# A change to a kernel

A Trainium2 kernel in raw Bass. Each change is traced through the code before it is run; then its result is given, and at the end why.

## The inputs

From the reference program:

~~~python
D_MODEL = 1024
BATCH = 1
SEQ = 1024
DEPTH = 1
CHUNK = 64
Q_BLOCK = 128
EPS = 1e-6
DA_HEADS = 4
DA_HEAD_DIM = 64
DA_V_DIM = 2 * DA_HEAD_DIM
DA_QK = DA_HEADS * 2 * DA_HEAD_DIM
DA_WIDTH = DA_HEADS * DA_V_DIM
GDN_HEADS = 4
GDN_K_DIM = 128
GDN_V_DIM = 128
GDN_QK = GDN_HEADS * GDN_K_DIM
GDN_WIDTH = GDN_HEADS * GDN_V_DIM
CONV_WIDTH = 4
N_BRANCHES = 2
D_IN = 2 * DA_QK + 2 * DA_WIDTH + 2 * GDN_QK + 2 * GDN_WIDTH + 2 * GDN_HEADS + N_BRANCHES * D_MODEL
kernel_name = "hybrid_diffattn_gdn_gated_merge"
_drawn_inputs = setup_inputs
def setup_inputs(seed: int = 0) -> dict:
    key = jax.random.key(seed)
    ks = jax.random.split(key, 16)
    f32 = jnp.float32
    x = jax.random.normal(ks[0], (BATCH, SEQ, D_MODEL), f32)
    norm_w = 1.0 + 0.02 * jax.random.normal(ks[1], (DEPTH, D_MODEL), f32)
    w_in = jax.random.normal(ks[2], (DEPTH, D_MODEL, D_IN), f32) * D_MODEL ** -0.5
    da_q_gain = 1.0 + 0.02 * jax.random.normal(ks[3], (DEPTH, DA_HEAD_DIM), f32)
    da_k_gain = 1.0 + 0.02 * jax.random.normal(ks[4], (DEPTH, DA_HEAD_DIM), f32)
    da_lambda = 0.1 * jax.random.normal(ks[5], (DEPTH, 4, DA_HEAD_DIM), f32)
    da_out_gain = 1.0 + 0.02 * jax.random.normal(ks[6], (DEPTH, DA_V_DIM), f32)
    gdn_conv_w = jax.random.normal(ks[7], (DEPTH, CONV_WIDTH, 2 * GDN_QK + GDN_WIDTH), f32) * CONV_WIDTH ** -0.5
    gdn_a_log = jnp.log(jax.random.uniform(ks[8], (DEPTH, GDN_HEADS), f32, 1.0, 16.0))
    dt = jnp.exp(jax.random.uniform(ks[9], (DEPTH, GDN_HEADS), f32, math.log(1e-3), math.log(1e-1)))
    gdn_dt_bias = dt + jnp.log(-jnp.expm1(-dt))
    gdn_norm_w = 1.0 + 0.02 * jax.random.normal(ks[10], (DEPTH, GDN_V_DIM), f32)
    w_up_da = jax.random.normal(ks[11], (DEPTH, DA_WIDTH, D_MODEL), f32) * DA_WIDTH ** -0.5
    w_up_gdn = jax.random.normal(ks[12], (DEPTH, GDN_WIDTH, D_MODEL), f32) * GDN_WIDTH ** -0.5
    w_out = jax.random.normal(ks[13], (DEPTH, D_MODEL, D_MODEL), f32) * D_MODEL ** -0.5
    return {"x": x, "norm_w": norm_w, "w_in": w_in, "da_q_gain": da_q_gain,
            "da_k_gain": da_k_gain, "da_lambda": da_lambda, "da_out_gain": da_out_gain,
            "gdn_conv_w": gdn_conv_w, "gdn_a_log": gdn_a_log, "gdn_dt_bias": gdn_dt_bias,
            "gdn_norm_w": gdn_norm_w, "w_up_da": w_up_da, "w_up_gdn": w_up_gdn, "w_out": w_out}
def setup_inputs(seed=0):
    import zlib
    import numpy as np
    out = dict(_drawn_inputs(seed))
    spreads = {}
    factors = {'norm_w': 3.653,
     'da_q_gain': 8.0,
     'da_k_gain': 8.0,
     'da_lambda': 3.821,
     'da_out_gain': 8.0,
     'gdn_norm_w': 8.0}
    for name, (base, spread) in spreads.items():
        noise = np.random.default_rng([zlib.crc32(name.encode()), seed]).standard_normal(out[name].shape)
        drawn = base * np.exp(spread * noise) if base else spread * noise
        out[name] = __import__('jax').numpy.asarray(drawn.astype(out[name].dtype))
    for name, factor in factors.items():
        out[name] = (out[name] * factor).astype(out[name].dtype)
    return out
~~~

## The kernel

This version passes the check below. Parts that the changes do not touch are left out, as marked.

~~~python
import math
from contextlib import ExitStack
import concourse.bass as bass
from concourse import mybir
F32 = mybir.dt.float32
F32R = mybir.dt.float32r
ALU = mybir.AluOpType
ACT = mybir.ActivationFunctionType
AX = mybir.AxisListType
P = 128
SEQ, DM = 1024, 1024
NT = SEQ // P
NK = DM // P
HALF = 512
CHUNK = 64
HEADS = 4
HD = 128
SUB = 64
# ... lines 19 to 28 left out
LEVELS = 3
NEG = -1.0e30
class Signal:
    def __init__(self, sem, per=1, lead=0):
        self.sem, self.per, self.lead = sem, per, lead
    def at(self, step, k=None):
        return step * self.per + (self.lead + (self.per if k is None else k))
def hybrid_block(nc, x, norm_w, w_in, da_q_gain, da_k_gain, da_lambda, da_out_gain, conv_w,
                 gdn_a_log, gdn_dt_bias, gdn_norm_w, w_up_da, w_up_gdn, w_out, out):
    ctx = ExitStack()
    with ctx:
        def sig(name, per=1, lead=0):
            return Signal(ctx.enter_context(nc.semaphore(name)), per, lead)
        def sb(scope, name, shape, dt=F32):
            return scope.enter_context(nc.sbuf_tensor(name, shape, dt))
# ... lines 44 to 54 left out
        ident = sb(ctx, "ident", [P, P])
        tri = sb(ctx, "tri", [P, P])
        all_ones = sb(ctx, "all_ones", [P, P])
        vec_rows = sb(ctx, "vec_rows", [64, P])
        vec = sb(ctx, "vec", [P, 64])
        half_conv = sb(ctx, "half_conv", [P, 12, TAPS])
        gain_b = sb(ctx, "gain_b", [P, 1])
        gain_a = sb(ctx, "gain_a", [P, 1])
        gain_qk = sb(ctx, "gain_qk", [P, 1])
        neg_lam = sb(ctx, "neg_lam", [P, 1])
        mask_lhs = sb(ctx, "mask_lhs", [P, P])
        neg_rows = sb(ctx, "neg_rows", [P, CHUNK])
        ones1 = sb(ctx, "ones1", [P, 1])
        token_scalars = sb(ctx, "token_scalars", [P, 8, NT, HEADS])
        a_dt = sb(ctx, "a_dt", [P, 2, HEADS])
        neg_half = sb(ctx, "neg_half", [P, 64])
        lam_rows = sb(ctx, "lam_rows", [P, 4, SUB])
        lam_junk = sb(ctx, "lam_junk", [P, SUB])
        lam_s = sb(ctx, "lam_s", [P, 4])
# ... lines 74 to 84 stand in the diff
        S = sb(scope_ab, "S", [P, HEADS, P])
        masks = sb(scope_ab, "masks", [P, 2, P])
        mask_neg = sb(scope_ab, "mask_neg", [P, P])
        unit = sb(scope_ab, "unit", [P, BLK])
        neg_unit = sb(scope_ab, "neg_unit", [P, 1])
        block_of = sb(scope_ab, "block_of", [P, N_BLK])
        even_odd = sb(scope_ab, "even_odd", [P, 2])
        scope = ExitStack()
        pre = sb(scope, "pre", [P, TAPS - 1 + SEQ])
        acc = sb(scope, "acc", [P, SEQ])
        th = sb(scope, "th", [P, SEQ])
        cw = sb(scope, "cw", [P, TAPS])
        ab_rows = sb(scope, "ab_rows", [8, SEQ])
        ab = sb(scope, "ab", [P, NT, 8])
        qk_st = sb(scope, "qk_st", [P, 2, 8, P])
# ... lines 100 to 105 left out
        scope = ExitStack()
# ... lines 107 to 110 left out
        at = sb(scope, "at", [P, 2, HEADS, P])
# ... lines 112 to 136 left out
        scope = ExitStack()
# ... lines 138 to 144 left out
        k_tok = sb(scope, "k_tok", [P, NT, 2, SUB])
# ... lines 146 to 159 left out
        scope = ExitStack()
# ... lines 161 to 165 left out
        scope = ExitStack()
        x_res = sb(scope, "x_res", [P, NT, DM])
        out_sb = sb(scope, "out_sb", [P, NT, DM])
        scope.close()
        m32 = zv[:, 0:8, :]
        vec_loaded = sig("vec_loaded")
        lam_loaded = sig("lam_loaded")
        ab_loaded = sig("ab_loaded")
        x_loaded = [sig(f"x_loaded{b}", 16) for b in range(NT)]
        consts_ready = sig("consts_ready")
        vec_T = sig("vec_T")
        vec_ready = sig("vec_ready")
        lam_sums = sig("lam_sums")
        lam_exp = sig("lam_exp")
        lam_ready = sig("lam_ready")
        row_sq_dve = sig("row_sq_dve")
# ... lines 182 to 188 stand in the diff
        w_loaded = [sig(f"w_loaded{b}", 16) for b in range(2)]
        w_hi_ready = sig("w_hi_ready")
        w_lo_ready = sig("w_lo_ready", lead=2)
        w_used = sig("w_used", lead=2)
        proj_half0 = sig("proj_half0")
        proj_out = sig("proj_out", 2, lead=2)
        conv_w_ready = sig("conv_w_ready")
        conv_acc = sig("conv_acc", TAPS, lead=TAPS)
        conv_th = sig("conv_th", lead=1)
        conv_done = sig("conv_done", lead=1)
        z_th_ready = sig("z_th_ready")
        z_silu = sig("z_silu", lead=1)
        ab_T = sig("ab_T")
        a2_dve = sig("a2_dve")
        a2_act = sig("a2_act")
# ... lines 204 to 289 left out
        m_hi_ready = sig("m_hi_ready")
        m_lo_ready = sig("m_lo_ready")
        x_res_loaded = sig("x_res_loaded", 16 * NT)
        out_mm = sig("out_mm", NT - 1)
        out_sum = sig("out_sum", NT, lead=NT)
        stored = sig("stored", 16)
        G_AB, G_ZB, G_FILL = 12, 13, 17
        G_QK = G_FILL + 2 * NT - 1
        G_C = G_QK + 2
        LAST_TILES = 3
        G_END = G_C + 4 * (HEADS - 1) + LAST_TILES
        PAIR_D = G_END
        PAIR_E = PAIR_D + NK
        passed = sig("passed")
        def settle(eng):
# ... lines 305 to 311 stand in the diff
        B_AT = {"state": 0, "products": 5, "v_new": 8, "update": 14, "X": 52, "Y4": 57, "X4": 62, "V4": 66, "out": 66,
                "Y5": 70, "X5": 75, "V5": 79, "Y6": 83, "V6": 87}
        def b_place(t, what):
            if t < 0:
                return 0 if what == "products" else B_AT[what] + B_FIRST - B_STEPS
            if t == NT - 1 and what == "out":
                return B_FIRST + t * B_STEPS + B_AT["X"]
            return B_FIRST + t * B_STEPS + B_AT[what]
        def b_events():
            events = []
            for g in range(B_TILES):
                events += [(48 * g + 24, "split", g, 0), (48 * g + 36, "take", g, 0),
                           (48 * g + 48, "take", g, 1), (48 * g + 48, "split", g, 1)]
            return events
        C_START, C_TILE = (24, 16, 8), (6, 5, 4, 3)
# ... lines 327 to 350 left out
        VEC_ROWS = [(0, conv_w[0].rearrange("w (c p) -> (w c) p", p=P)), (48, norm_w[0].rearrange("(k p) -> k p", p=P)),
                    (56, gdn_norm_w), (57, da_out_gain), (58, da_q_gain), (59, da_k_gain)]
# ... lines 353 to 361 left out
        def h_bank(n):
            return n if n < NK else (2 + n - NK if n < NK + 6 else n - NK - 4)
# ... lines 364 to 372 left out
        g_dram_rows = g_dram.ap().rearrange("t h n -> (t h) n")
        gate_b_flat = gate_b[:, :, :].rearrange("p n s -> p (n s)")
        block = ctx.enter_context(nc.Block())
        @block.sync
        def _(sp):
            def load_slab(pair, b, src):
                sp.wait_ge(w_lo_ready.sem, w_lo_ready.at(pair * 2 + (b - 2)))
                settle(sp)
                dst = w_raw[:, b, :]
                if len(src.shape) == 3:
                    dst = dst.rearrange("p (k n) -> p k n", k=src.shape[1])
                sp.dma_start(dst, src).then_inc(w_loaded[b].sem, 16)
            def load_tile(pair, col):
                for b in range(2):
                    load_slab(pair, b, w_in_k[:, 4 * b:4 * b + 4, bass.ds(col, P)])
# ... lines 388 to 398 stand in the diff
            sp.dma_start(a_dt[:, 1, :], gdn_dt_bias.broadcast_to([P, HEADS])).then_inc(ab_loaded.sem, 16)
            with sp.Fori(1, 12) as j:
                load_tile(j, j * P + COL_QB)
            load_tile(G_AB, COL_AB)
            with sp.Fori(0, HEADS) as j:
                load_tile(j + G_ZB, j * P + (COL_QB + 3 * WIDTH))
            def store_gate(t):
                sp.wait_ge(proj_out.sem, proj_out.at(t * 2 + (G_FILL + 1)))
                settle(sp)
                sp.dma_start(gate_dram_flat[bass.ds(t * P, P), :], gate_st[:, :]).then_inc(gate_stored.sem, 16)
            load_tile(G_FILL, COL_VA)
            load_tile(G_FILL + 1, COL_GATE)
            with sp.Fori(1, NT - 1) as t:
                load_tile(t * 2 + G_FILL, t * P + COL_VA)
                store_gate(t - 1)
# ... lines 414 to 418 left out
            with sp.Fori(1, HEADS) as h:
                load_tile(h * 4 + (G_C - 4), h * P + COL_QA)
                load_tile(h * 4 + (G_C - 3), h * P + COL_KA)
                for i in range(2):
                    load_tile(h * 4 + (G_C - 2 + i), h * P + (COL_GATE + DM + (HEADS * i - 1) * P))
            for i in range(2):
                load_tile(G_C + 4 * (HEADS - 1) + i, COL_GATE + DM + (HEADS * i + HEADS - 1) * P)
# ... lines 426 to 429 left out
            def load_gate(j, b):
                sp.wait_ge(gate_stored.sem, gate_stored.at(NT - 2))
                sp.wait_ge(c_y.sem, c_y.at(HEADS * NT - 1))
                sp.wait_ge(d_gated.sem, d_gated.at(j * 2 + (b - 2)))
                settle(sp)
                sp.dma_start(gate_a[:, b, :], gate_dram_flat[bass.ds((j * 2 + b) * P, P), :]).then_inc(gate_loaded[b].sem, 16)
            with sp.Fori(0, NK // 2 - 1) as j:
# ... lines 437 to 442 left out
            for c in range(2):
                for k in range(NK):
                    load_slab(PAIR_E + c * NK // 2 + k // 2, k % 2, w_out_k[:, k, c * HALF:(c + 1) * HALF])
                    for t in {7: [NT - 2, NT - 1]}.get(k, [k - 1] if k else []) if c == 0 else []:
                        sp.wait_ge(w_used.sem, w_used.at(PAIR_E * 2 - 1))
                        sp.wait_ge(d_gated.sem, d_gated.at(NK - 1))
                        sp.dma_start(x_res[:, t, :], x_t[:, t, :]).then_inc(x_res_loaded.sem, 16)
                    if c == 1:
                        sp.wait_ge(out_sum.sem, out_sum.at(0, k + 1))
                        sp.dma_start(out_t[:, k, 0:HALF], out_sb[:, k, 0:HALF]).then_inc(stored.sem, 16)
            for t in range(NT):
                sp.wait_ge(out_sum.sem, out_sum.at(1, t + 1))
                sp.dma_start(out_t[:, t, HALF:DM], out_sb[:, t, HALF:DM]).then_inc(stored.sem, 16)
            sp.wait_ge(stored.sem, stored.at(2 * NT - 1))
        @block.gpsimd
        def _(pool):
            made = [0]
            def link(ins):
                made[0] += 1
                ins.then_inc(consts_ready.sem, 1)
                pool.wait_ge(consts_ready.sem, made[0])
            pool.sem_inc(w_lo_ready.sem, w_lo_ready.lead)
            pool.sem_inc(qk_pow.sem, qk_pow.lead)
            link(pool.memset(ident[:, :], 0.0))
            link(pool.affine_select(out=ident[:, :], in_=ident[:, :], compare_op=ALU.not_equal, fill=1.0,
# ... lines 468 to 478 left out
            assert made[0] == N_CONSTS
# ... lines 480 to 483 left out
            def row_pow(t):
                pool.wait_ge(row_ms_ready.sem, row_ms_ready.at(t))
                pool.tensor_tensor(row_r[:, t:t + 1], row_ms[:, t:t + 1], neg_half[:, 0:1], ALU.pow)\
                    .then_inc(row_r_ready.sem, 1)
# ... lines 488 to 563 left out
                                       neg_half[:, 0:2 * NT], ALU.pow).then_inc(c_r.sem, 1)
                stream("start", 0)
                stream("start", 1)
                for t in range(NT):
                    stream("scores", t)
                    pool.wait_ge(c_oms.sem, c_oms.at(h * NT + t))
                    pool.tensor_tensor(at_s[:, 4:5], at_s[:, 3:4], neg_half[:, 0:1], ALU.pow).then_inc(c_opow.sem, 1)
                    stream("output", t)
            with pool.Fori(0, HEADS - 1) as h:
                head(h, False)
            head(HEADS - 1, True)
            with pool.Fori(0, NK) as p:
                for b in range(2):
                    split_lo(p + (PAIR_D + 1), b)
            with pool.Fori(0, NK - 1) as p:
                for b in range(2):
# ... lines 580 to 589 stand in the diff
            act.sem_inc(c_pT_sb.sem, c_pT_sb.lead)
            act.sem_inc(c_vtok.sem, c_vtok.lead)
            act.sem_inc(st_sq.sem, st_sq.lead)
            def split_hi(pair, b):
                act.wait_ge(w_loaded[b].sem, w_loaded[b].at(pair))
                act.wait_ge(w_used.sem, w_used.at(pair * 2 + (b - 2)))
# ... lines 596 to 632 stand in the diff
            act.activation(lam_s[:, 2:4], lam_s[:, 0:2], ACT.Exp).then_inc(lam_exp.sem, 1)
            def take_bank(dst, g, pair, half, func=ACT.Copy, scale=1.0):
                if half == 0:
                    act.wait_ge(proj_half0.sem, proj_half0.at(g))
                else:
                    act.wait_ge(w_used.sem, w_used.at(pair * 2 + 1))
                n = dst.shape[0]
                settle(act)
                act.activation(dst, PS[0:n, half, :], func, scale=scale).then_inc(proj_out.sem, 1)
            def conv_tile(g):
                split_hi(g + 1, 0)
                act.wait_ge(conv_acc.sem, conv_acc.at(g - 1))
                for half in range(2):
                    at = TAPS - 1 + half * HALF
                    take_bank(pre[:, at:at + HALF], g, g, half)
# ... lines 648 to 660 left out
            act.activation(log1p[:, 2, :, :], log1p[:, 1, :, :], ACT.Exp, scale=-1.0).then_inc(a2_act.sem, 1)
            act.activation(log1p[:, 7, :, :], ab[:, :, HEADS:2 * HEADS], ACT.Exp, scale=-1.0).then_inc(a2_act.sem, 1)
            def z_tile(j):
                split_hi(j + (G_ZB + 1), 0)
                for half in range(2):
# ... lines 666 to 668 left out
                    act.activation(sq8[:, half, :, :].rearrange("p c d -> p (c d)"), banks(2 + 2 * half), ACT.Square)\
# ... lines 670 to 676 left out
                act.activation(th[:, :], zv_flat[:, bass.ds(j * SEQ, SEQ)], ACT.Tanh, scale=0.5).then_inc(z_th_ready.sem, 1)
# ... lines 678 to 712 left out
            def decay_row(t):
# ... lines 714 to 720 left out
                act.activation(egl[:, t % 2, :], qd[:, :, P - 1], ACT.Copy).then_inc(eg_ready.sem, 1)
                if t + 1 < NT:
                    load_grow(t + 1)
            def take_X(t):
                act.wait_ge(x0_T.sem, x0_T.at(t))
                act.activation(X[:, :, :], bank4(2), ACT.Copy).then_inc(x0_ready.sem, 1)
            def take_Y(t, n):
                act.wait_ge(y_mm.sem, y_mm.at(t, n))
                rows = slice(CHUNK, P) if n == LEVELS else slice(0, P)
                act.activation(Y[rows, :], PS[rows, 3, 0:HEADS * CHUNK], ACT.Copy).then_inc(y_ready.sem, 1)
            def take_V(t, n):
                act.wait_ge(v_mm.sem, v_mm.at(t, n))
                level = 3 + n
                act.activation(halves(V[:, :, :], level, 1), halves(bank4(5), level, 1), ACT.Copy).then_inc(v_ready.sem, 1)
            def take_corner(t):
                act.wait_ge(v_mm.sem, v_mm.at(t, LEVELS))
                act.activation(V[0:CHUNK, :, CHUNK:P], PS[0:CHUNK, 4, 0:HEADS * CHUNK].rearrange("p (h n) -> p h n", h=HEADS),
                               ACT.Copy, scale=-1.0).then_inc(v_ready.sem, 1)
            def scaled_k(t):
# ... lines 740 to 742 left out
                for h in range(HEADS):
                    act.activation(k_tail[:, t % 2, h, :], bank4(2)[:, h, :], ACT.Copy, scale=token_scalars[:, 4, t, h:h + 1])\
                        .then_inc(kv_scaled.sem, 1)
            def scaled_v(t):
# ... lines 747 to 751 left out
                for h in range(HEADS):
                    act.activation(v_in[:, h, :], bank4(3)[:, h, :], ACT.Copy, scale=token_scalars[:, 2, t, h:h + 1])\
                        .then_inc(kv_scaled.sem, 1)
            def take_v_new(t):
# ... lines 756 to 758 left out
                act.activation(v_new[:, :, :], bank4(7), ACT.Copy).then_inc(vnew_ready.sem, 1)
            def out_squares(t):
                act.wait_ge(o_mm.sem, o_mm.at(t))
                for h in range(HEADS):
                    if h == 0 and t > 0:
                        act.wait_ge(on_T.sem, on_T.at(t - 1))
                    act.activation(on_b[:, h, :], bank4(6)[:, h, :], ACT.Square, accum_out=o_ss[:, h:h + 1])\
# ... lines 766 to 804 left out
            def head(h, last):
# ... lines 806 to 820 left out
                for s in (1, 0):
                    act.wait_ge(c_kT1.sem, c_kT1.at(h, 2 - s))
                    act.activation(qk_sq[:, s, :], banks(4 - 2 * s), ACT.Square).then_inc(c_sq.sem, 1)
                act.wait_ge(c_z.sem, h + 1)
                settle(act)
                act.activation(z_th[:, :], zv_flat[:, bass.ds(h * SEQ + 8 * SEQ, SEQ)], ACT.Tanh, scale=0.5)\
# ... lines 827 to 830 left out
                act.activation(v_tok[:, :, :].rearrange("p t d -> p (t d)"), banks(6), ACT.Copy).then_inc(c_vtok.sem, 1)
                act.wait_ge(c_kT2.sem, c_kT2.at(h))
                act.activation(k_hi[:, :], banks(2), ACT.Copy, scale=gain_qk[:, 0:1]).then_inc(c_kT.sem, 1)
                def exps(t):
# ... lines 835 to 838 left out
                    for m in range(2):
                        act.activation(prob[:, m, 0:n], banks(2 + 2 * m)[:, 0:n], ACT.Exp, bias=nm[:, m:m + 1],
                                       scale=r_qk[:, 0, t, m:m + 1], accum_out=l_sum[:, m:m + 1]).then_inc(c_p.sem, 1)
                exps(0)
                stream("start", 1)
                for t in range(NT):
# ... lines 845 to 848 left out
                    act.activation(probT[:, 0:t + 1, :].rearrange("p t d -> p (t d)"), banks(6)[:, 0:n], ACT.Copy)\
# ... lines 850 to 854 left out
                    act.activation(o_junk[:, :], PS[:, 6, 0:P], ACT.Square, accum_out=at_s[:, 0:1]).then_inc(c_oss.sem, 1)
# ... lines 856 to 861 left out
            for i, half, k in Y_ORDER:
                toks = slice(half * HALF, (half + 1) * HALF)
                act.activation(y_hi[:, 4 * i + k, toks], zv[:, (8, 0)[i] + k, toks], ACT.Copy).then_inc(yhi_ready.sem, 1)
            def round_m(n):
                act.wait_ge(d_gated.sem, d_gated.at(n))
                settle(act)
                act.activation(h_hi_flat[:, bass.ds(n * SEQ, SEQ)], zv_flat[:, bass.ds(n * SEQ, SEQ)], ACT.Copy, scale=0.5)\
                    .then_inc(m_hi_ready.sem, 1)
            split_hi(PAIR_D + 1, 0)
            split_hi(PAIR_D + 1, 1)
            with act.Fori(1, NK) as n:
                split_hi(n + (PAIR_D + 1), 0)
                round_m(n - 1)
                split_hi(n + (PAIR_D + 1), 1)
            act.wait_ge(d_gated.sem, d_gated.at(NK - 1))
            act.activation(h_hi[:, NK - 1, :], m32[:, NK - 1, :], ACT.Copy, scale=0.5).then_inc(m_hi_ready.sem, 1)
            with act.Fori(0, NK - 1) as p:
                for b in range(2):
                    split_hi(p + (PAIR_E + 1), b)
        @block.tensor
        def _(pe):
            pe.sem_inc(w_used.sem, w_used.lead)
            for s_ in (c_kT1, c_pT, c_o, st_T):
                pe.sem_inc(s_.sem, s_.lead)
# ... lines 886 to 909 stand in the diff
                yield None
                pe.matmul(dst, w, lo, start=False, stop=False)
                yield None
                mm = pe.matmul(dst, lo_w, hi, start=False, stop=last)
                yield mm
            def projection(g, pair, first=False):
                order = [(0, 0), (1, 0), (0, 1), (1, 1)] if first else [(0, 0), (0, 1), (1, 0), (1, 1)]
                for kh, half in order:
                    pe.wait_ge(w_lo_ready.sem, w_lo_ready.at(pair * 2 + kh))
                    if kh == 0:
                        pe.wait_ge(proj_out.sem, proj_out.at(g - 1, half + 1))
                    for k in range(4):
                        if first:
                            pe.wait_ge(h_lo_ready.sem, h_lo_ready.at(half * NK + 4 * kh + k))
                        cols = slice(k * P, (k + 1) * P)
                        toks = slice(half * HALF, (half + 1) * HALF)
                        steps = three_passes(PS[:, half, :], w_hi[:, kh, cols], w_lo[:, kh, cols],
                                             h_hi[:, 4 * kh + k, toks], h_lo[:, 4 * kh + k, toks],
                                             kh == 0 and k == 0, kh == 1 and k == 3)
                        for mm in steps:
                            if mm is not None and k == 3:
                                if half == 1:
                                    mm.then_inc(w_used.sem, 1)
                                elif kh == 1:
                                    mm.then_inc(proj_half0.sem, 1)
                            yield
            def whole(steps):
                for _ in steps:
                    pass
            def take(steps, n):
# ... lines 940 to 954 stand in the diff
                fill = projection(j + G_ZB, j + G_ZB)
                take(fill, 12)
                if between is not None:
                    between()
                take(fill, 14)
                for b in range(2):
                    pe.wait_ge(st_ready.sem, st_ready.at(j * 2 + b))
                    pe.wait_ge(st_sq.sem, st_sq.at(j * 2 + (b - 2)))
                    for c in range(8):
                        last = pe.transpose(PS[:, 2 + 2 * b + c // 4, (c % 4) * P:(c % 4 + 1) * P], qk_st[:, b, c, :], ident[:, :])
                    last.then_inc(st_T.sem, 1)
                    take(fill, 6 if b == 0 else 48)
            def ab_transposes():
                pe.wait_ge(proj_out.sem, proj_out.at(G_AB))
                for t in range(NT):
                    last = pe.transpose(PS[:, 6, t * 8:(t + 1) * 8], ab_rows[:, t * P:(t + 1) * P], ident[0:8, 0:8])
# ... lines 971 to 997 left out
            def products(t):
# ... lines 999 to 1004 left out
                each_head(lambda h: pe.transpose(bank4(2)[:, h, :], k(h), ident[:, :]), kv_T)
                each_head(lambda h: pe.transpose(bank4(3)[:, h, :], v(h), ident[:, :]), kv_T)
# ... lines 1007 to 1029 left out
            def out_transpose(t):
# ... lines 1031 to 1033 left out
                each_head(lambda h: pe.transpose(bank4(7)[:, h, :], on_b[:, h, :], ident[:, :]), on_T)
            def first_X(t):
                pe.wait_ge(v0_ready.sem, v0_ready.at(t))
                pe.wait_ge(kv_scaled.sem, kv_scaled.at(t, HEADS))
                each_head(lambda h: pe.transpose(bank4(2)[:, h, :], V[:, h, :], ident[:, :]), x0_T)
# ... lines 1039 to 1055 left out
            def level_V(t, n):
                pe.wait_ge(x_ready.sem, x_ready.at(t, n))
                each_head(lambda h: pe.transpose(bank4(5)[:, h, :], X[:, h, :], ident[:, :]), v_mm)
# ... lines 1059 to 1104 left out
            def qk_transposes(h):
                pe.wait_ge(c_p.sem, c_p.at(h * NT - 1))
                pe.wait_ge(proj_out.sem, proj_out.at(h * 4 + (G_C - 3)))
                for s in (1, 0):
                    for t in range(NT):
                        mm = pe.transpose(PS[:, 4 - 2 * s + t // 4, (t % 4) * P:(t % 4 + 1) * P],
                                          qk_raw[:, s, t * P:(t + 1) * P], ident[:, :])
                    mm.then_inc(c_kT1.sem, 1)
            def out_transpose(st):
                pe.wait_ge(c_on.sem, c_on.at(st))
                pe.transpose(PS[:, 7, 0:P], on_a[:, :], ident[:, :]).then_inc(c_oT.sem, 1)
            def head(h, last):
# ... lines 1117 to 1120 left out
                for t in range(NT):
                    mm = pe.transpose(PS[:, 6 + t // 4, (t % 4) * P:(t % 4 + 1) * P], v_st[:, t * P:(t + 1) * P], ident[:, :])
                mm.then_inc(c_vT.sem, 1)
                take(fill, start[1])
                pe.wait_ge(c_ktok.sem, c_ktok.at(h))
                for t in range(NT):
                    mm = pe.transpose(PS[:, 2 + t // 4, (t % 4) * P:(t % 4 + 1) * P],
                                      k_tok[:, t, :, :].rearrange("p s d -> p (s d)"), ident[:, :])
                mm.then_inc(c_kT2.sem, 1)
# ... lines 1130 to 1133 left out
                def scores(t):
                    n = (t + 1) * P
                    q_cols = slice(t * P, (t + 1) * P)
                    rows = [slice(m * SUB, (m + 1) * SUB) for m in range(2)]
                    pe.wait_ge(c_p.sem, c_p.at(h * NT + t - 1, 2))
                    for at in range(0, n, HALF):
                        to = min(at + HALF, n)
                        for q, k, first in ((q_hi, k_hi, True), (q_hi, k_lo, False), (q_lo, k_hi, False)):
                            for m in range(2):
                                pe.matmul(PS[:, 2 + 2 * m + at // HALF, 0:to - at], q[rows[m], q_cols], k[rows[m], at:to],
                                          start=first, stop=False, skip_group_check=True)
                    end = (n - 1) % HALF + 1
                    for m in range(2):
                        pe.matmul(PS[:, 2 + 2 * m + (n - 1) // HALF, end - CHUNK:end], mask_lhs[rows[m], :],
                                  neg_rows[rows[m], :], start=False, stop=True, skip_group_check=True)\
                            .then_inc(c_s.sem, 1)
                scores(0)
                for t in range(NT):
# ... lines 1152 to 1163 left out
                    for k in range(t + 1):
                        mm = pe.transpose(PS[:, 6 + k // 4, (k % 4) * P:(k % 4 + 1) * P], prob_c[:, k * P:(k + 1) * P], ident[:, :])
                    mm.then_inc(c_pT.sem, 1)
                    take(fill, tile[2])
                    pe.wait_ge(c_pT_sb.sem, c_pT_sb.at(st))
                    for k in range(t + 1):
                        mm = pe.matmul(PS[:, 6, 0:P], probT[:, k, :], v_tok[:, k, :], start=(k == 0), stop=(k == t))
                    mm.then_inc(c_o.sem, 1)
# ... lines 1172 to 1185 left out
            with pe.Fori(0, NK) as n:
                for i in range(2):
                    pe.wait_ge(w_lo_ready.sem, w_lo_ready.at(n * 2 + (PAIR_D * 2 + i)))
                    for half in range(2):
                        pe.wait_ge(d_gated.sem, d_gated.at(n - 1, 1 + half + 2 * i))
                        for k in range(4):
                            pe.wait_ge(ylo_ready.sem, ylo_ready.at(Y_ORDER.index((i, half, k))))
                            cols, toks = slice(k * P, (k + 1) * P), slice(half * HALF, (half + 1) * HALF)
                            for mm in three_passes(PS[:, 2 + 2 * i + half, :], w_hi[:, i, cols], w_lo[:, i, cols],
                                                   y_hi[:, 4 * i + k, toks], y_lo[:, 4 * i + k, toks], k == 0, k == 3):
                                if mm is not None and k == 3:
                                    mm.then_inc((d_up if half == 0 else w_used).sem, 1)
            pe.wait_ge(proj_out.sem, proj_out.at(G_END - 1))
            with pe.Fori(0, 2) as c:
                for k in range(NK):
# ... lines 1201 to 1204 left out
                    for t in order:
# ... lines 1206 to 1212 left out
                        mm = pe.matmul(PS[:, t, :], h_lo[:, k, toks], w_hi[:, b, :], start=False, stop=(k == NK - 1))
                        if t == order[-1]:
                            mm.then_inc(w_used.sem, 1)
                        elif k == NK - 1:
                            mm.then_inc(out_mm.sem, 1)
        @block.vector
        def _(dve):
            for s_ in (conv_acc, conv_done, z_silu, c_z, c_ms, st_sum, c_pc, c_on, c_y, d_gated, out_sum):
                dve.sem_inc(s_.sem, s_.lead)
            def channel_parameters():
                dve.wait_ge(vec_T.sem, 1)
                dve.tensor_copy(vec[:, 0:60], PS[:, 7, 0:60]).then_inc(vec_ready.sem, 1)
                dve.wait_ge(vec_ready.sem, 1)
                dve.tensor_scalar(half_conv[:, :, :].rearrange("p c w -> p w c"),
                                  vec[:, 0:48].rearrange("p (w c) -> p w c", c=12), 0.5, None, ALU.mult).then_inc(vec_ready.sem, 1)
                dve.tensor_scalar(gain_b[:, :], vec[:, 56:57], 0.5, None, ALU.mult).then_inc(vec_ready.sem, 1)
                dve.tensor_scalar(gain_a[:, :], vec[:, 57:58], 0.5 * (1.0 - LAMBDA_INIT), None, ALU.mult).then_inc(vec_ready.sem, 1)
                dve.scalar_tensor_tensor(out=gain_qk[:, :], in0=vec[:, 58:59], scalar=SUB ** -0.5, in1=vec[:, 59:60],
                                         op0=ALU.mult, op1=ALU.mult).then_inc(vec_ready.sem, 1)
            def square_rows(t):
# ... lines 1233 to 1244 stand in the diff
                dve.wait_ge(h_hi_ready.sem, h_hi_ready.at(n))
                dve.scalar_tensor_tensor(out=h_lo[:, k, toks], in0=PS[:, h_bank(n), :], scalar=vec[:, 48 + k:49 + k],
                                         in1=h_hi[:, k, toks].bitcast(F32), op0=ALU.mult, op1=ALU.subtract)\
# ... lines 1248 to 1268 stand in the diff
                    dve.wait_ge(lam_sums.sem, 1)
                dve.tensor_tensor_reduce(lam_junk[:, :], lam_rows[:, 2 * i, :], lam_rows[:, 2 * i + 1, :], 1.0, 0.0,
                                         ALU.mult, ALU.add, lam_s[:, i:i + 1]).then_inc(lam_sums.sem, 1)
            dve.wait_ge(lam_exp.sem, 1)
            dve.tensor_tensor(neg_lam[:, :], lam_s[:, 3:4], lam_s[:, 2:3], ALU.subtract).then_inc(lam_ready.sem, 1)
            dve.wait_ge(lam_ready.sem, 1)
            dve.tensor_scalar(neg_lam[:, :], neg_lam[:, :], -LAMBDA_INIT, None, ALU.add).then_inc(lam_ready.sem, 1)
            dve.wait_ge(consts_ready.sem, N_CONSTS)
            dve.reduce_sum(unit[:, :], ident[:, :].rearrange("p (b i) -> p i b", i=BLK), AX.X).then_inc(units_ready.sem, 1)
            dve.reduce_sum(block_of[:, :], ident[:, :].rearrange("p (b i) -> p b i", i=BLK), AX.X).then_inc(units_ready.sem, 1)
            dve.tensor_scalar(mask_neg[:, :], tri[:, :], -1.0, -NEG, ALU.add, ALU.mult).then_inc(units_ready.sem, 1)
            dve.wait_ge(units_ready.sem, 3)
            dve.tensor_scalar(neg_unit[:, :], unit[:, 0:1], -1.0, None, ALU.mult).then_inc(units_ready.sem, 1)
            dve.reduce_sum(even_odd[:, :], block_of[:, :].rearrange("p (q e) -> p e q", e=2), AX.X).then_inc(units_ready.sem, 1)
            dve.wait_ge(h_lo_ready.sem, h_lo_ready.at(2 * NK - 1))
            dve.memset(pre[:, 0:TAPS - 1], 0.0).then_inc(pre_zero.sem, 1)
            dve.wait_ge(pre_zero.sem, 1)
            dve.wait_ge(vec_ready.sem, 5)
            with dve.Fori(0, 12) as c:
# ... lines 1288 to 1292 left out
                for tap in range(TAPS):
                    src = pre[:, tap:tap + SEQ]
                    if tap == 0:
                        ins = dve.tensor_scalar(acc[:, :], src, cw[:, 0:1], None, ALU.mult)
                    else:
                        dve.wait_ge(conv_acc.sem, conv_acc.at(c, tap))
                        ins = dve.scalar_tensor_tensor(out=acc[:, :], in0=src, scalar=cw[:, tap:tap + 1], in1=acc[:, :],
                                                       op0=ALU.mult, op1=ALU.add)
                    ins.then_inc(conv_acc.sem, 1)
                dve.wait_ge(conv_th.sem, conv_th.at(c))
                dve.scalar_tensor_tensor(out=conv_flat[:, bass.ds(c * SEQ, SEQ)], in0=th[:, :], scalar=1.0, in1=acc[:, :],
                                         op0=ALU.add, op1=ALU.mult).then_inc(conv_done.sem, 1)
# ... lines 1305 to 1309 left out
            def z_tile(j):
                for b in range(2):
# ... lines 1312 to 1316 left out
                    dve.tensor_scalar(qk_ms[:, b, :], qk_ms[:, b, :], EPS, None, ALU.add).then_inc(st_sum.sem, 1)
                dve.wait_ge(z_th_ready.sem, z_th_ready.at(j))
                z = zv_flat[:, bass.ds(j * SEQ, SEQ)]
                dve.scalar_tensor_tensor(out=z, in0=th[:, :], scalar=1.0, in1=z, op0=ALU.add, op1=ALU.mult)\
# ... lines 1321 to 1335 left out
            link(dve.tensor_tensor(L[0], ab[:, :, 0:HEADS], bc(a_dt[:, 1, :]), ALU.add))
# ... lines 1337 to 1340 left out
            link(dve.tensor_scalar(L[3], L[2], 2.0, None, ALU.add))
# ... lines 1342 to 1344 left out
            link(dve.tensor_scalar(L[5], L[4], 2.0 / 15, 2.0 / 13, ALU.mult, ALU.add))
            for n in (11, 9, 7, 5, 3, 1):
                link(dve.tensor_tensor(L[5], L[5], L[4], ALU.mult))
                link(dve.tensor_scalar(L[5], L[5], 2.0 / n, None, ALU.add))
            link(dve.tensor_tensor(L[5], L[5], L[3], ALU.mult))
            link(dve.scalar_tensor_tensor(out=L[5], in0=L[0], scalar=0.0, in1=L[5], op0=ALU.max, op1=ALU.add))
            link(dve.scalar_tensor_tensor(out=T[6], in0=L[5], scalar=-1.0, in1=bc(a_dt[:, 0, :]), op0=ALU.mult, op1=ALU.mult))
            assert done[0] == A2_G, done[0]
            link(dve.tensor_scalar(L[6], L[7], 1.0, None, ALU.add))
# ... lines 1354 to 1386 left out
            def rest(t):
                dve.wait_ge(kv_scaled.sem, kv_scaled.at(t))
                dve.wait_ge(ks_mm.sem, ks_mm.at(t))
                for h in range(HEADS):
                    dve.scalar_tensor_tensor(out=r_in[:, h, :], in0=bank4(7)[:, h, :], scalar=scalar(3, t, h), in1=v_in[:, h, :],
                                             op0=ALU.mult, op1=ALU.add).then_inc(r_ready.sem, 1)
# ... lines 1393 to 1395 left out
            def triangles(t):
# ... lines 1397 to 1408 left out
                dve.scalar_tensor_tensor(out=u_diag[:, :, :], in0=u_quad[:, :, BLK:2 * BLK], scalar=even_odd[:, 1:2],
                                         in1=u_diag[:, :, :], op0=ALU.mult, op1=ALU.add).then_inc(u_diag_ready.sem, 1)
# ... lines 1411 to 1417 left out
            def first_column(t):
# ... lines 1419 to 1422 left out
                dve.scalar_tensor_tensor(out=v_diag[:, :, 1:BLK], in0=u_rows[0][:, :, :], scalar=neg_unit[:, 0:1],
                                         in1=unit[:, 1:BLK].unsqueeze(1).broadcast_to([P, HEADS, BLK - 1]),
                                         op0=ALU.mult, op1=ALU.add).then_inc(v_diag_ready.sem, 1)
# ... lines 1426 to 1441 left out
            def carried(t):
                dve.wait_ge(s_mm.sem, s_mm.at(t))
                if t > 0:
                    dve.wait_ge(sg_ready.sem, sg_ready.at(t))
                    dve.tensor_tensor(S[:, :, :], Sg[:, :, :], bank4(7), ALU.add).then_inc(s_ready.sem, 1)
                else:
                    dve.tensor_copy(S[:, :, :], bank4(7)).then_inc(s_ready.sem, 1)
            def out_mean(t):
# ... lines 1450 to 1455 left out
                dve.tensor_scalar(o_ms[:, :], o_ms[:, :], 1.0 / HD, EPS, ALU.mult, ALU.add).then_inc(o_ms_ready.sem, 1)
# ... lines 1457 to 1501 left out
            def head(h):
# ... lines 1503 to 1507 left out
                for s in (1, 0):
                    dve.wait_ge(c_sq.sem, c_sq.at(h, 2 - s))
                    ms = r_ms[:, s, :, :].rearrange("p t s -> p (t s)")
                    dve.reduce_sum(ms, qk_sq[:, s, :].rearrange("p (n d) -> p n d", d=SUB), AX.X).then_inc(c_ms.sem, 1)
                    dve.wait_ge(c_ms.sem, c_ms.at(h, 3 - 2 * s))
                    dve.tensor_scalar(ms, ms, 1.0 / SUB, EPS, ALU.mult, ALU.add).then_inc(c_ms.sem, 1)
                dve.wait_ge(c_r.sem, c_r.at(h, 1))
                dve.wait_ge(c_kT1.sem, c_kT1.at(h))
                dve.tensor_tensor(k_tok[:, :, :, :], banks(2).rearrange("p (t s d) -> p t s d", s=2, d=SUB),
                                  r_qk[:, 1, :, :].unsqueeze(3).broadcast_to([P, NT, 2, SUB]), ALU.mult)\
# ... lines 1518 to 1520 left out
                dve.scalar_tensor_tensor(out=z, in0=z_th[:, :], scalar=1.0, in1=z, op0=ALU.add, op1=ALU.mult)\
# ... lines 1522 to 1536 left out
                def combine(t):
# ... lines 1538 to 1549 left out
                    dve.scalar_tensor_tensor(out=prob_c[:, 0:n], in0=prob[:, 1, 0:n], scalar=at_s[:, 8:9],
                                             in1=prob[:, 0, 0:n], op0=ALU.mult, op1=ALU.add).then_inc(c_pc.sem, 1)
                maxima(0)
                combine(0)
                for t in range(NT):
# ... lines 1555 to 1561 left out
                    dve.tensor_scalar(at_s[:, 3:4], at_s[:, 2:3], EPS, None, ALU.add).then_inc(c_oms.sem, 1)
# ... lines 1563 to 1588 left out
            def merge(n, gates_b):
# ... lines 1590 to 1592 left out
                for i, g in enumerate((g_a, g_b)):
                    if i == 0 and n < NK - 1:
                        dve.wait_ge(gate_loaded[n % 2].sem, gate_loaded[n % 2].at(n // 2))
                    for half in range(2):
# ... lines 1597 to 1600 left out
                        dve.scalar_tensor_tensor(out=g[half], in0=g[half], scalar=1.0, in1=PS[:, 2 + 2 * i + half, :],
                                                 op0=ALU.add, op1=ALU.mult).then_inc(d_gated.sem, 1)
                    if i == 0 and n > 0:
                        m_rest(n - 1)
                for half in range(2):
                    dve.wait_ge(d_gated.sem, d_gated.at(n, 3 + half))
                    dve.tensor_tensor(zv_flat[:, bass.ds(n * SEQ + half * HALF, HALF)], g_a[half], g_b[half], ALU.add)\
# ... lines 1608 to 1612 left out
            for c in range(2):
                for t in range(NT):
# ... lines 1615 to 1619 left out
                    dve.tensor_tensor(out_sb[:, t, cols], PS[:, t, :], x_res[:, t, cols], ALU.add).then_inc(out_sum.sem, 1)
_INS = ["x", "norm_w", "w_in", "da_q_gain", "da_k_gain", "da_lambda", "da_out_gain", "gdn_conv_w",
        "gdn_a_log", "gdn_dt_bias", "gdn_norm_w", "w_up_da", "w_up_gdn", "w_out"]
def kernel(**inputs):
# ... lines 1624 to 1628 left out
    for name in _INS:
        a = _np.ascontiguousarray(inputs[name])
        arrays[f"in_{name}"] = a
        args.append(nc.dram_tensor(f"in_{name}", a.shape, F32, kind="ExternalInput").ap())
    args.append(nc.dram_tensor("out_0", (1, SEQ, DM), F32, kind="ExternalOutput").ap())
# ... lines 1634 to 1636 left out
~~~

## The check

Each version is built for the chip and then run in the instruction-level simulator with its race detector on. The run must end, and the outputs must be finite and agree with the reference within bounds. A version can fail by a data race, a semaphore race, a deadlock, NaN or inf, wrong values, a read of memory that it has not written, or a refusal by the build. The simulator fills memory that was never written with NaN and refuses most reads of bytes that still belong to an earlier tile.

## Change 1, to the kernel above

~~~diff
--- before.py
+++ after.py
@@ -74,11 +74,11 @@
         PS = ctx.enter_context(nc.psum_tensor("PS", [P, 8, HALF], F32))
         scope = ExitStack()
         x_in = sb(scope, "x_in", [P, NT, DM])
-        diag_r = sb(scope, "diag_r", [P, NT, P])
         row_sq = sb(scope, "row_sq", [P, NT])
         row_ms = sb(scope, "row_ms", [P, NT])
         row_r = sb(scope, "row_r", [P, NT])
         sq_junk = sb(scope, "sq_junk", [P, 2, DM])
+        act_junk = sb(scope, "act_junk", [P, 1])
         scope.close()
         scope_ab = ExitStack()
         conv_out = sb(scope_ab, "conv_out", [P, 12, SEQ])
@@ -182,7 +182,9 @@
         row_sq_act = sig("row_sq_act")
         row_ms_ready = sig("row_ms_ready")
         row_r_ready = sig("row_r_ready")
-        diag_ready = sig("diag_ready")
+        x_scaled = sig("x_scaled")
+        table_ready = sig("table_ready")
+        norm_loaded = sig("norm_loaded")
         xT_ready = sig("xT_ready")
         h_hi_ready = sig("h_hi_ready")
         h_lo_ready = sig("h_lo_ready")
@@ -305,7 +307,7 @@
             eng.sem_inc(passed.sem, 1)
         A2_ABS, A2_G, A2_DECAY, A2_ALL = 4, 24, 28, 34
         N_CONSTS, N_UNITS = 11, 5
-        WARM = 10
+        WARM = 14
         Y_ORDER = [(i, half, k) for i in range(2) for half in range(2) for k in range(4)]
         B_TILES = 2 * NT + 1
         B_FIRST, B_STEPS = 122, 90
@@ -388,11 +390,17 @@
             sp.sem_inc(gate_stored.sem, gate_stored.lead)
             def load_x(t):
                 sp.dma_start(x_in[:, t, :], x_rows[t * P:(t + 1) * P, :]).then_inc(x_loaded[t].sem, 16)
+            def load_vec(row, col, src):
+                sp.dma_start(vec_rows[row:row + src.shape[0], col:col + src.shape[1]], src).then_inc(vec_loaded.sem, 16)
             for t in range(NT // 2):
                 load_x(t)
             load_tile(0, COL_QB)
             for t in range(NT // 2, NT):
                 load_x(t)
+            for row, rows in VEC_ROWS:
+                load_vec(row, 0, rows)
+            for row, rows in ((58, da_q_gain), (59, da_k_gain)):
+                load_vec(row, SUB, rows)
             sp.dma_start(lam_rows[:, :, :].rearrange("p a b -> p (a b)"),
                           da_lambda.rearrange("o a b -> o (a b)").broadcast_to([P, 4 * SUB])).then_inc(lam_loaded.sem, 16)
             sp.dma_start(a_dt[:, 0, :], gdn_a_log.broadcast_to([P, HEADS])).then_inc(ab_loaded.sem, 16)
@@ -580,10 +588,9 @@
                     split_lo(p + (PAIR_E + 1), b)
         @block.scalar
         def _(act):
-            for row, src in VEC_ROWS:
-                act.dma_start(vec_rows[row:row + src.shape[0], 0:src.shape[1]], src).then_inc(vec_loaded.sem, 16)
-            for row, src in ((58, da_q_gain), (59, da_k_gain)):
-                act.dma_start(vec_rows[row:row + 1, SUB:P], src).then_inc(vec_loaded.sem, 16)
+            act.dma_start(vec[:, 48:56], norm_w[0].rearrange("(k p) -> p k", p=P), allow_slow_non_contiguous=True).then_inc(norm_loaded.sem, 16)
+            act.wait_ge(consts_ready.sem, 1)
+            act.activation(act_junk[:, :], ident[:, 0:1], ACT.Square).then_inc(table_ready.sem, 1)
             act.sem_inc(proj_out.sem, proj_out.lead)
             act.sem_inc(conv_th.sem, conv_th.lead)
             act.sem_inc(c_p.sem, c_p.lead)
@@ -596,37 +603,26 @@
                 act.activation(w_hi[:, b, :], w_raw[:, b, :], ACT.Copy).then_inc(w_hi_ready.sem, 1)
             def square_rows(t):
                 act.wait_ge(x_loaded[t].sem, x_loaded[t].at(0))
-                act.activation(sq_junk[:, 1, :], x_in[:, t, :], ACT.Square, accum_out=row_sq[:, t:t + 1])\
+                act.activation(sq_junk[:, t % 2, :], x_in[:, t, :], ACT.Square, accum_out=row_sq[:, t:t + 1])\
                     .then_inc(row_sq_act.sem, 1)
-                act.wait_ge(row_sq_act.sem, row_sq_act.at(t // 2))
-            def diagonal(t):
-                act.wait_ge(row_r_ready.sem, row_r_ready.at(t))
-                act.activation(diag_r[:, t, :], ident[:, :], ACT.Copy, scale=row_r[:, t:t + 1]).then_inc(diag_ready.sem, 1)
             def round_h(n):
                 half, k = n // NK, n % NK
                 act.wait_ge(xT_ready.sem, xT_ready.at(n))
                 if n == 0:
-                    act.wait_ge(vec_ready.sem, 1)
+                    act.wait_ge(norm_loaded.sem, 16)
                 act.activation(h_hi[:, k, half * HALF:(half + 1) * HALF], PS[:, h_bank(n), :], ACT.Copy,
                                scale=vec[:, 48 + k:49 + k]).then_inc(h_hi_ready.sem, 1)
-            square_rows(1)
-            diagonal(0)
-            diagonal(1)
-            square_rows(3)
-            diagonal(2)
-            diagonal(3)
+            for t in range(1, NT // 2):
+                if t == 3:
+                    act.wait_ge(row_sq_act.sem, row_sq_act.at(0))
+                square_rows(t)
             for b in range(2):
                 split_hi(0, b)
-            square_rows(5)
-            for n in range(NK):
-                round_h(n)
-                if n == 1:
-                    square_rows(7)
-                    diagonal(4)
-                    diagonal(5)
-                if n == 2:
-                    diagonal(6)
-                    diagonal(7)
+            for t in range(NT // 2, NT):
+                act.wait_ge(row_sq_act.sem, row_sq_act.at(t - 3))
+                square_rows(t)
+                round_h(2 * (t - NT // 2))
+                round_h(2 * (t - NT // 2) + 1)
             for n in range(NK, 2 * NK):
                 round_h(n)
             act.wait_ge(lam_sums.sem, 2)
@@ -886,24 +882,21 @@
             pe.wait_ge(consts_ready.sem, 2)
             for n in range(WARM):
                 pe.matmul(PS[:, n % 2, 0:P], ident[:, :], ident[:, :], start=True, stop=True)
-            def scaled_transpose(t, n):
+            def transpose_x(t, n):
                 half, k = n // NK, n % NK
-                return pe.matmul(PS[:, h_bank(n), (t % 4) * P:(t % 4 + 1) * P], x_in[:, t, k * P:(k + 1) * P],
-                                 diag_r[:, t, :], start=True, stop=True)
+                return pe.transpose(PS[:, h_bank(n), (t % 4) * P:(t % 4 + 1) * P], x_in[:, t, k * P:(k + 1) * P], ident[:, :])
             def first_half():
                 for t in range(NT // 2):
-                    pe.wait_ge(diag_ready.sem, diag_ready.at(t))
-                    if t == 0:
-                        pe.wait_ge(vec_ready.sem, 1)
+                    pe.wait_ge(x_scaled.sem, x_scaled.at(t))
                     for k in range(NK):
-                        mm = scaled_transpose(t, k)
+                        mm = transpose_x(t, k)
                         if t == NT // 2 - 1:
                             mm.then_inc(xT_ready.sem, 1)
             def second_half(k):
-                pe.wait_ge(diag_ready.sem, diag_ready.at(NT - 1))
+                pe.wait_ge(x_scaled.sem, x_scaled.at(NT - 1))
                 pe.wait_ge(h_lo_ready.sem, h_lo_ready.at(k + 2))
                 for t in range(NT // 2, NT):
-                    mm = scaled_transpose(t, NK + k)
+                    mm = transpose_x(t, NK + k)
                 mm.then_inc(xT_ready.sem, 1)
             def three_passes(dst, w, lo_w, hi, lo, first, last):
                 pe.matmul(dst, w, hi, start=first, stop=False)
@@ -940,15 +933,16 @@
                 for _ in range(n):
                     next(steps, None)
             first_tile = projection(0, 0, first=True)
-            pe.wait_ge(vec_loaded.sem, 16 * (len(VEC_ROWS) + 2))
-            pe.transpose(PS[:, 7, 0:60], vec_rows[0:60, :], ident[0:60, 0:60]).then_inc(vec_T.sem, 1)
-            pe.wait_ge(consts_ready.sem, N_CONSTS)
             first_half()
             take(first_tile, 6)
             for k in range(NK):
                 take(first_tile, 3)
                 second_half(k)
             whole(first_tile)
+            pe.wait_ge(consts_ready.sem, N_CONSTS)
+            pe.wait_ge(vec_loaded.sem, 16 * (len(VEC_ROWS) + 2))
+            pe.wait_ge(h_lo_ready.sem, h_lo_ready.at(2 * NK - 1))
+            pe.transpose(PS[:, 7, 0:60], vec_rows[0:60, :], ident[0:60, 0:60]).then_inc(vec_T.sem, 1)
             with pe.Fori(1, G_ZB) as g:
                 whole(projection(g, g))
             def z_tile(j, between=None):
@@ -1233,12 +1227,15 @@
                 dve.wait_ge(x_loaded[t].sem, x_loaded[t].at(0))
                 dve.tensor_tensor_reduce(sq_junk[:, 0, :], x_in[:, t, :], x_in[:, t, :], 1.0, 0.0, ALU.mult, ALU.add,
                                          row_sq[:, t:t + 1]).then_inc(row_sq_dve.sem, 1)
-                dve.wait_ge(row_sq_dve.sem, row_sq_dve.at(t // 2))
+                dve.wait_ge(row_sq_dve.sem, row_sq_dve.at(0))
             def mean_square(t):
-                if t % 2:
-                    dve.wait_ge(row_sq_act.sem, row_sq_act.at(t // 2))
+                if t > 0:
+                    dve.wait_ge(row_sq_act.sem, row_sq_act.at(t - 1))
                 dve.tensor_scalar(row_ms[:, t:t + 1], row_sq[:, t:t + 1], 1.0 / DM, EPS, ALU.mult, ALU.add)\
                     .then_inc(row_ms_ready.sem, 1)
+            def scale_rows(t):
+                dve.wait_ge(row_r_ready.sem, row_r_ready.at(t))
+                dve.tensor_scalar(x_in[:, t, :], x_in[:, t, :], row_r[:, t:t + 1], None, ALU.mult).then_inc(x_scaled.sem, 1)
             def rest_of_h(n):
                 half, k = n // NK, n % NK
                 toks = slice(half * HALF, (half + 1) * HALF)
@@ -1248,21 +1245,18 @@
                     .then_inc(h_lo_ready.sem, 1)
             square_rows(0)
             mean_square(0)
+            for t in range(NT // 2):
+                scale_rows(t)
+                mean_square(t + 1)
+            for n in range(NK):
+                rest_of_h(n)
+                if n % 2 == 0:
+                    scale_rows(NT // 2 + n // 2)
+                    if n < 6:
+                        mean_square(NT // 2 + 1 + n // 2)
+            for n in range(NK, 2 * NK):
+                rest_of_h(n)
             channel_parameters()
-            mean_square(1)
-            square_rows(2)
-            mean_square(2)
-            mean_square(3)
-            square_rows(4)
-            mean_square(4)
-            mean_square(5)
-            rest_of_h(0)
-            rest_of_h(1)
-            square_rows(6)
-            mean_square(6)
-            mean_square(7)
-            for n in range(2, 2 * NK):
-                rest_of_h(n)
             dve.wait_ge(lam_loaded.sem, 16)
             for i in range(2):
                 if i:
~~~

### Trace

1. The hunks in order.
- SBUF: `diag_r` goes and `act_junk` [P,1] arrives in the first overlay scope.
- Semaphores: `diag_ready` goes; `x_scaled`, `table_ready` and `norm_loaded` arrive.
- `WARM` goes from 10 to 14, matmuls on banks 0 and 1.
- Sync queue: the eight `vec_rows` loads move there.
- Scalar head: a DMA of norm_w into `vec[:, 48:56]`, a wait on `consts_ready`, and one Square reading `ident`.
- Scalar squares: rows 1 to 7 now use `sq_junk[:, t % 2, :]`; `diagonal` goes; `round_h(0)` waits on `norm_loaded`.
- Tensor: real transposes of a scaled `x_in`; the `vec_rows` transpose into bank 7 moves after the first projection.
- Vector: squares row 0 only, scales `x_in` in place, and runs `channel_parameters` last.

2. Space. `diag_r` took 8*128*4 = 4096 bytes per partition and `act_junk` takes 4. The scope shrinks, so no sum is needed.

3. The vector loads. `load_vec(row, 0, rows)` gives [48,128], [8,128], [1,128], [1,128], [1,64], [1,64]; the two extra loads fill columns 64:128 of rows 58 and 59. Eight DMAs each add 16, and the PE waits for `16 * (len(VEC_ROWS) + 2)` = 128, the full total. Every byte of rows 0 to 59 is written before the transpose.

4. The early norm_w DMA. Who reads `vec[:, 48+k]` first? ACT does, in `round_h(0)`, after `act.wait_ge(norm_loaded.sem, 16)`. DVE reads it in `rest_of_h(0)` after `h_hi_ready`, which ACT increments only after that wait. The later overwrite `dve.tensor_copy(vec[:, 0:60], ...)` follows `vec_T`. That follows the PE wait on `h_lo_ready.at(15)` = 16, and so follows all 16 ACT and DVE reads. It is ordered.

5. The new Square: `act.wait_ge(consts_ready.sem, 1)` then `act.activation(act_junk[:, :], ident[:, 0:1], ACT.Square)`. What does value 1 mean? In Pool, `link` adds 1 per instruction. The first is `pool.memset(ident[:, :], 0.0)`, giving 1. Pool waits for 1 as well, then issues `pool.affine_select(out=ident[:, :], in_=ident[:, :], ...)`, whose completion gives 2. At value 1 both engines are released: ACT reads column 0 of `ident` while Pool rewrites all of `ident`. Does Pool wait for ACT? The printed link waits only on `consts_ready`, and `table_ready` is named by no printed wait. Nor does ACT wait for 2, as the PE does with `pe.wait_ge(consts_ready.sem, 2)`. The Trainium architecture page says that engines run in parallel and synchronize only through semaphores. This read and this write have no order between them, and they become ready at the same moment. This is a data race, although the value is discarded.

6. `sq_junk` slots. DVE `square_rows(0)` writes `sq_junk[:, 0, :]` after `x_loaded[0]`. ACT t=1 writes slot 1. ACT t=2 writes slot 0, having waited only for `x_loaded[2]`. Does anything put DVE's write before it? `row_sq_dve` is waited on by DVE alone, and ACT waits for nothing derived from DVE before t=2. These are two unordered writes from different engines to the same 4 KiB row, a second race. Within ACT the slots are safe: t=3 waits `at(0)` = 1, covering t=1; t=4 waits `at(1)` = 2, covering t=2; t=7 waits `at(4)` = 5, covering t=5.

7. Row statistics. ACT squares in order 1 to 7, so row t brings `row_sq_act` to t. `mean_square(t)` waits `at(t - 1)` = t. For t=1, 4 and 7 the waits are 1, 4 and 7, which match. `scale_rows(t)` overwrites `x_in[:, t]` after `row_r_ready` reaches t+1; that pow depends on `row_ms`, hence on the finished square. For t=0, DVE waits for its own square. The in-place scaling is ordered after the other reader.

8. Transposes. `first_half` waits `x_scaled.at(t)` = t+1 per row. The output [128,128] F32 with an F32 identity is the form already used elsewhere. Second half: k=0 goes to bank 2 and waits for `h_lo_ready` 3, so n=2 is consumed. k=5 goes to bank 7 and waits 8, so n=7 is consumed. k=6 goes back to bank 2 and waits 9, so n=8 is consumed; k=7 goes to bank 3 and waits 10. The 14 warm matmuls on banks 0 and 1 stay on the PE queue ahead of the transposes; matmuls complete in order.

9. Could the new order form a cycle? DVE runs scale 0, ms 1, up to scale 3, ms 4. Here ms 4 needs ACT square 4, which follows `split_hi(0, b)` and needs only loads and its own counts. Then `rest_of_h(0)` needs `round_h(0)`, which needs `first_half` with `x_scaled` 4, already given. ms 5 at n=0 needs square 5, after `round_h(1)`, which needs only `xT_ready` 2. At n=4, ms 7 needs square 7, after `round_h(5)`, available from the first half. `scale_rows(7)` follows `rest_of_h(6)`, and `second_half(0)` needs it; `rest_of_h(6)` needs only first-half data. The first nine steps of `first_tile` touch kh=0, k=0..2 and need `h_lo_ready` up to 3. No cycle shows. Pool's order of `row_pow` and `split_lo` is left out, so nothing is concluded about it.

10. Moved bank 7 transpose. Bank 7 was last used by n=13; `h_lo_ready` 16 covers its reads. DVE then waits `vec_T`, and `dve.wait_ge(vec_ready.sem, 5)` still precedes the convolution. `whole(first_tile)` does not need `vec_ready`, so the move adds no loop.

11. Weighing. The arithmetic and the dependency chain appear sound, and neither race would alter a used value: one feeds a junk cell, the other is a junk row. The check runs a race detector, and both pairs have no ordering edge. The `ident` pair comes first, during constant set-up, with both parties released by the same semaphore value; the `sq_junk[:, 0, :]` pair comes next. The forecast is a reported data race, on `ident` first.

Verdict before the run: it fails with a data race (chance of passing: 4 in 100).

### Result

The version failed with a data race.

~~~text
RaceCondition: Single-core race (core 0)
WRITE(ident) without proper synchronization with prior op READ(ident) which is Activation instruction #2, but this WRITE is only synchronized with Activation instructions through #0.
Prior Instruction I-1051 : ACT Activation wait:S[consts_ready]>=1 out=[dt.float32@act_junk_set:[[1, 128], [1, 1]]] in=[dt.float32@ident_set:[[128, 128], [1, 1]], 0, 1, 0] func=ActivationFunctionType.Square  update:S[table_ready]++1
Current Instruction I-571 :  PL TensorScalarAffineSelect out=[dt.float32@ident_set:[[128, 128], [1, 128]]] in=[R[Pool_val_1065353216_572], dt.float32@ident_set:[[128, 128], [1, 128]]] base=0 pattern=[[-1, 128]] channel_multiplier=1 compare_op=AluOpType.not_equal fill_value=nan  update:S[consts_ready]++1
~~~

## Trying a fix

Step 5 found it: the message's prior op is `READ(ident)` by Activation #2 at `consts_ready` >= 1, the current one Pool's `TensorScalarAffineSelect`. The read needs count 2. Step 6's `sq_junk` pair is also mended: ACT's t=2 square must wait for `row_sq_dve` 1.

~~~diff
--- before.py
+++ after.py
@@ -590,5 +590,5 @@
         def _(act):
             act.dma_start(vec[:, 48:56], norm_w[0].rearrange("(k p) -> p k", p=P), allow_slow_non_contiguous=True).then_inc(norm_loaded.sem, 16)
-            act.wait_ge(consts_ready.sem, 1)
+            act.wait_ge(consts_ready.sem, 2)
             act.activation(act_junk[:, :], ident[:, 0:1], ACT.Square).then_inc(table_ready.sem, 1)
             act.sem_inc(proj_out.sem, proj_out.lead)
@@ -614,4 +614,6 @@
                                scale=vec[:, 48 + k:49 + k]).then_inc(h_hi_ready.sem, 1)
             for t in range(1, NT // 2):
+                if t == 2:
+                    act.wait_ge(row_sq_dve.sem, row_sq_dve.at(0))
                 if t == 3:
                     act.wait_ge(row_sq_act.sem, row_sq_act.at(0))
~~~

Count 2 follows the `affine_select`, the same point from which the PE reads `ident`. `row_sq_dve.at(0)` is 1, given by the one DVE square, which needs only `x_loaded[0]`, so the new wait closes no cycle. Space and counts stay as they are. The remaining risk is a later race or a cycle through Pool's left-out order of `row_pow` and `split_lo`; the printed dependencies make either unlikely. Chance of passing: 84 in 100.

The patched version passed the check.

The run confirms that both pairs are now ordered and that no further race or deadlock shows in the simulator; the patched version was not run on a chip. It cures the fault at the cost of two overlaps: the dummy Square with the `affine_select`, and ACT's row 2 with DVE's row 0. "must wait" is too strong: a junk row of its own for DVE would do. Neither hunk was tested alone.

## Why change 1 failed

The rule is in the code: a read released by the same count as the next writer needs an edge to that writer or a wait that covers its write. The architecture page adds that engines synchronize only through semaphores. Before the change ACT first read `ident` in `diagonal(0)`, after `row_r_ready`, which Pool raises after its constants, and `sq_junk` had one slot per engine.

On a chip the order is equally open, but the read damages nothing, ACT has its own SBUF port by the SBUF page, and no printed line reads `act_junk`. No value would be harmed by this pair (not run).

The trace in hindsight. The forecast before the first run was right, and step 5 decided it. Step 6 found a second race on `sq_junk[:, 0, :]`. The code supports it, but the failing run stopped earlier and never reported it; the patched version orders that pair as well. Recounted without change: the 128 of step 3, the slot waits 1, 2 and 5, the bank waits 3, 8, 9 and 10, and the five `vec_ready` increments. Step 9 left Pool's order of `row_pow` and `split_lo` open because those lines are left out; the patched version keeps the new order and ends, which settles that in the simulator only.

To carry over. When a change adds an early dummy read of a constant that is built in several counted steps, check that its wait covers the last step that writes the bytes it reads, or that the next step that writes them waits for the read. When squares move between engines, check that any two writes to a shared junk slot are still ordered: by a wait, or within one engine by a wait or an explicit drain.
